# A change to a kernel

A Trainium2 kernel in Tile. Each change is traced through the code before it is run; then its result is given, and at the end why.

## The inputs

From the reference program:

~~~python
D_MODEL = 1024
BATCH = 1
SEQ = 1024
DEPTH = 2
D_INNER = 2 * D_MODEL
D_MLSTM = D_INNER // 2
D_RET = D_INNER - D_MLSTM
N_HEADS_MLSTM = 4
N_HEADS_RET = 4
HD_M = D_MLSTM // N_HEADS_MLSTM
HD_R = D_RET // N_HEADS_RET
CONV_K = 4
CHUNK = 64
EPS = 1e-6
ROPE_BASE = 10000.0
D_IN_PROJ = 5 * D_MLSTM + 2 * N_HEADS_MLSTM + 4 * D_RET
kernel_name = 'hybrid_mlstm_retention_parallel_heads'
_drawn_inputs = setup_inputs
def setup_inputs(seed: int = 0) -> dict:
    key = jax.random.key(seed)
    ks = jax.random.split(key, 16)
    f32 = jnp.float32
    x = jax.random.normal(ks[0], (BATCH, SEQ, D_MODEL), f32)
    c = jax.random.normal(ks[1], (BATCH, D_MODEL), f32)
    offset = jax.random.randint(ks[2], (BATCH, 1), 0, 4096, dtype=jnp.int32)
    positions = offset + jnp.arange(SEQ, dtype=jnp.int32)[None, :]
    w_ada = jax.random.normal(ks[3], (DEPTH, D_MODEL, 3 * D_MODEL), f32) * (0.5 * D_MODEL ** -0.5)
    b_ada = jax.random.normal(ks[4], (DEPTH, 3 * D_MODEL), f32) * 0.02
    norm_g = 1.0 + 0.02 * jax.random.normal(ks[5], (DEPTH, D_MODEL), f32)
    w_in = jax.random.normal(ks[6], (DEPTH, D_MODEL, D_IN_PROJ), f32) * (D_MODEL ** -0.5)
    conv_w = jax.random.normal(ks[7], (DEPTH, CONV_K, 2 * D_MLSTM), f32) * (CONV_K ** -0.5)
    conv_b = jax.random.normal(ks[8], (DEPTH, 2 * D_MLSTM), f32) * 0.02
    b_igate = jax.random.normal(ks[9], (DEPTH, N_HEADS_MLSTM), f32) * 0.1
    b_fgate = (jnp.linspace(3.0, 6.0, N_HEADS_MLSTM, dtype=f32)[None, :]
               + 0.1 * jax.random.normal(ks[10], (DEPTH, N_HEADS_MLSTM), f32))
    gn_m = 1.0 + 0.02 * jax.random.normal(ks[11], (DEPTH, D_MLSTM), f32)
    gn_r = 1.0 + 0.02 * jax.random.normal(ks[12], (DEPTH, D_RET), f32)
    w_out = jax.random.normal(ks[13], (DEPTH, D_INNER, D_MODEL), f32) * (D_INNER ** -0.5)
    final_g = 1.0 + 0.02 * jax.random.normal(ks[14], (D_MODEL,), f32)
    return {'x': x, 'c': c, 'positions': positions, 'w_ada': w_ada, 'b_ada': b_ada,
            'norm_g': norm_g, 'w_in': w_in, 'conv_w': conv_w, 'conv_b': conv_b,
            'b_igate': b_igate, 'b_fgate': b_fgate, 'gn_m': gn_m, 'gn_r': gn_r,
            'w_out': w_out, 'final_g': final_g}
def setup_inputs(seed=0):
    import zlib
    import numpy as np
    out = dict(_drawn_inputs(seed))
    spreads = {}
    factors = {'norm_g': 6.316,
     'conv_b': 64.0,
     'b_igate': 200.0,
     'gn_m': 22.254,
     'gn_r': 8.0,
     'final_g': 24.489}
    for name, (base, spread) in spreads.items():
        noise = np.random.default_rng([zlib.crc32(name.encode()), seed]).standard_normal(out[name].shape)
        drawn = base * np.exp(spread * noise) if base else spread * noise
        out[name] = __import__('jax').numpy.asarray(drawn.astype(out[name].dtype))
    for name, factor in factors.items():
        out[name] = (out[name] * factor).astype(out[name].dtype)
    return out
~~~

## The kernel

This version passes the check below. Parts that the changes do not touch are left out, as marked.

~~~python
import math
from contextlib import ExitStack
import numpy as np
import concourse.bass as bass
import concourse.tile as tile
from concourse import mybir
from concourse.masks import make_identity
from concourse._compat import with_exitstack
F32 = mybir.dt.float32
F32R = mybir.dt.float32r
I32 = mybir.dt.int32
AF = mybir.ActivationFunctionType
# ... lines 13 to 15 left out
P = 128
D = 1024
T = 1024
DEPTH = 2
HD = 256
NH = 4
KT = D // P
HALF = 512
CH = 256
NCH = T // CH
EPS = 1e-6
OFF_MQ, OFF_MK, OFF_MV, OFF_MO, OFF_MZ, OFF_I = 0, 1024, 2048, 3072, 4096, 5120
OFF_RQ, OFF_RK, OFF_RV, OFF_RZ = 5128, 6152, 7176, 8200
MAG_Q = 1.5 * 2.0 ** 17
MAG_I = 1.5 * 2.0 ** 23
# ... lines 31 to 37 stand in the diff
    return t % 2 if t // 2 in WHOLE else 0
def span(j):
    return CH if j in WHOLE else P
GAMMA = [1.0 - 2.0 ** (-5.0 - h) for h in range(NH)]
C_FREQ = 0
C_GS = 1
C_EPS = 9
C_KS = 17
N_CONST = 29
# ... lines 47 to 67 left out
def tile_hybrid_trunk(ctx, tc, x, xt, c, positions, w_ada, b_ada, norm_g, w_in, w_blk, w_val, conv_w, conv_b,
                      b_igate, b_fgate, gn_m, gn_r, w_out, final_g, consts, out):
    nc = tc.nc
    V, A, G, PE, Q = nc.vector, nc.scalar, nc.gpsimd, nc.tensor, nc.sync
    x = x[0]
    out = out[0]
    cst = ctx.enter_context(tc.tile_pool(name="cst", bufs=1))
    big = ctx.enter_context(tc.tile_pool(name="big", bufs=NB))
    wrk = ctx.enter_context(tc.tile_pool(name="wrk", bufs=2))
    dpool = ctx.enter_context(tc.tile_pool(name="dram", bufs=1, space=DRAM))
    pp = ctx.enter_context(tc.tile_pool(name="pp", bufs=4, space=PSUM))
    pa = ctx.enter_context(tc.tile_pool(name="pa", bufs=4, space=PSUM))
    uid = [0]
    def nm(s):
        uid[0] += 1
        return f"{s}_{uid[0]}"
# ... lines 84 to 90 stand in the diff
        return pp.tile([P, 512], F32, tag="x", bufs=2, name=nm("px"))
    def ps_z():
        return pp.tile([P, 512], F32, tag="z", bufs=2, name=nm("pz"))
    turn = [0]
    def ps_p():
        turn[0] ^= 1
        return ps_x() if turn[0] else ps_z()
    def f(ap):
        return ap.bitcast(F32)
    def late(ins):
        tc.keep_in_program_order(ins)
        return ins
    class Later:
        def __getattr__(self, name):
            call = getattr(nc.vector, name)
            return lambda *a, **k: late(call(*a, **k))
    clock = [0]
    pending = []
    def launch(gen, delay=0, last=0):
        uid[0] += 1
        pending.append([clock[0] + delay, uid[0] + last * 1000000, gen])
# ... lines 112 to 122 left out
    def begin(gen):
        launch(gen, next(gen), 1)
# ... lines 125 to 127 left out
    def run_units(gen):
        for _ in gen:
# ... lines 130 to 136 left out
    ones = cst.tile([P, 1], F32, tag="ones", name="ones")
    V.memset(ones, 1.0)
# ... lines 139 to 148 left out
    xdr = [dpool.tile([D, HALF], F32, name=f"xdr{i}") for i in range(2)]
    ndr = [[[dpool.tile([8, 32, HALF], F32, name=f"ndr{l}_{h}_{i}") for i in range(2)] for h in range(8)]
           for l in range(DEPTH)]
    gdr = [[[[dpool.tile([P, HALF], F32, name=f"gdr{l}_{h}_{m}_{i}") for i in range(2)] for m in range(2)]
            for h in range(8)] for l in range(DEPTH)]
    kdr = [[[dpool.tile([HD, HALF], F32, name=f"kdr{l}_{h}_{i}") for i in range(2)] for h in range(8)]
           for l in range(DEPTH)]
    qdr, kfr = ([[[dpool.tile([HD, HALF], F32, name=f"{n}{l}_{h}_{i}") for i in range(2)] for h in range(8)]
                 for l in range(DEPTH)] for n in ("qdr", "kfr"))
    vdr = [[[dpool.tile([2 * CH, HD], F32, name=f"vdr{l}_{h}_{j}") for j in range(NCH)] for h in range(8)]
           for l in range(DEPTH)]
    gbd = [dpool.tile([P, HALF], F32, name=f"gbd{i}") for i in range(2)]
# ... lines 161 to 165 left out
    gsh = [cst.tile([P, 2, KT], F32, tag=f"gsh{l}", name=f"gsh{l}") for l in range(DEPTH)]
# ... lines 167 to 171 left out
    def load_head_rows(l):
# ... lines 173 to 178 left out
        Q.dma_start(bg[0:4, :], b_fgate[l].unsqueeze(1))
        Q.dma_start(bg[32:36, :], b_igate[l].unsqueeze(1))
        return rows, bg
    def ada_cols(l, rows):
        cl = cst.tile([P, P], F32, tag=f"cols{l}", name=f"cols{l}")
        bg = None
        pt = ps_a()
        PE.transpose(pt[:, 0:32], rows[0:32, :], ident[0:32, 0:32])
        V.tensor_copy(cl[:, 0:8], pt[:, 0:8])
        V.tensor_copy(cl[:, 104:128], pt[:, 8:32])
        cols[l] = (cl, bg)
    def head_cols(l, rb):
        rows, bg = rb
        cl = cols[l][0]
        pt = ps_a()
        PE.transpose(pt[:, 0:96], rows[0:96, :], ident[0:96, 0:96])
        V.tensor_copy(cl[:, 8:24], pt[:, 0:16])
        V.tensor_scalar(cl[:, 88:96], pt[:, 80:88], 0.25, None, ALU.mult)
        for m, sign in ((0, 1.0), (1, -1.0)):
            a, b = ((x[:, y:y + 72].rearrange("p (c m) -> p c m", m=2)[:, :, m] for x, y in ((cl, 24), (pt, 16))))
            V.tensor_scalar(a[:, 0:32], b[:, 0:32], sign, None, ALU.mult)
            a, b = ((x[:, y:y + 8].rearrange("p (c m) -> p c m", m=2)[:, :, m] for x, y in ((cl, 96), (pt, 88))))
            V.tensor_scalar(a, b, 0.5 * sign, None, ALU.mult)
        cols[l] = (cl, bg)
# ... lines 203 to 207 left out
        pt = ps_a()
# ... lines 209 to 212 left out
    def finish_gsh(l, k, n, psh, psc):
        cl = cols[l][0]
# ... lines 215 to 233 left out
        for which in range(2):
# ... lines 235 to 238 left out
        acc = wt("acc", 512, NACC)
# ... lines 240 to 248 left out
    def ada_columns_later(l):
        cl = cols[l][0]
        for half in range(2):
# ... lines 252 to 267 left out
        for half in range(2):
# ... lines 269 to 293 left out
    def gate_cols(l, gcol):
        for half in range(2):
# ... lines 296 to 299 left out
            for i in range(4):
                PE.matmul(pt[:, i:i + 1], accs[0][:, i * P:(i + 1) * P], ones, start=True, stop=True)
# ... lines 302 to 304 left out
    def norm_scale(xt, sst, ccs=(0, 1), act_rows=(), rows=range(4)):
        for tt in rows:
            for cc in ccs:
                if tt in act_rows:
                    A.activation(xt[tt][cc], xt[tt][cc], AF.Copy, scale=sst[tt])
# ... lines 310 to 312 left out
        pt = ps_a()
# ... lines 314 to 316 left out
    def norm_evac(l, pt, k, on_act=False):
        hf = wt("acc", 512, NACC)
        if on_act:
            A.activation(hf, pt, AF.Identity, scale=gsh[l][:, 0, k:k + 1], bias=gsh[l][:, 1, k:k + 1])
# ... lines 321 to 329 left out
    def high(r, h=None):
        h = wt("wH", 512, NW, F32R) if h is None else h
        A.copy(h, r)
        return h
    def low(h, r, eng=G):
        lo = wt("R", 512, NR, F32R)
        eng.tensor_tensor(lo, r, f(h), ALU.subtract)
# ... lines 337 to 347 left out
    def half_block(pt, w, hT, half, k0, k1):
        for k in range(k0, k1):
            mm3(pt, w[k], hT[k][half], k == 0, k == KT - 1)
    def proj_units(w, hT, evac):
        for half in range(2):
            pt = ps_p()
            for k0 in (0, 4):
                half_block(pt, w, hT, half, k0, k0 + 4)
                if k0:
                    evac(half, pt)
                yield
    rdr = [[dpool.tile([P, HALF], F32, name=f"rdr{i}{j}") for i in range(2)] for j in range(2)]
    def rotary_tables():
        V = Later()
        c1, c2, c3 = two_pi_split()
        ts = [wt("acc", 512, NACC) for _ in range(3)]
        ang, turn, tmp, rnd, a1, pos = (t[:, i * CH:(i + 1) * CH] for t in ts for i in range(2))
        a2 = ang
        for n in range(4):
            i, cs = n // 2, slice((n % 2) * CH, (n % 2 + 1) * CH)
            if n == 0:
                Q.dma_start(pos.bitcast(I32), positions[0:1, 0:CH].to_broadcast([P, CH]))
                yield 2
            V.tensor_copy(ang, pos.bitcast(I32))
            if n < 3:
                Q.dma_start(pos.bitcast(I32), positions[0:1, (n + 1) * CH:(n + 2) * CH].to_broadcast([P, CH]))
            V.tensor_scalar(ang, ang, kc[:, C_FREQ:C_FREQ + 1], None, ALU.mult)
            V.tensor_copy(a1.bitcast(F32R), ang)
            V.tensor_tensor(a2, ang, a1, ALU.subtract)
# ... lines 377 to 380 left out
            for src, cc in ((a1, c2), (a2, c1), (a1, c1)):
                V.tensor_scalar(tmp, src, cc, None, ALU.mult)
                V.tensor_scalar(rnd, tmp, MAG_I, -MAG_I, ALU.add, ALU.add)
                V.tensor_tensor(tmp, tmp, rnd, ALU.subtract)
# ... lines 385 to 387 left out
            for which, sh, dst in parts:
# ... lines 389 to 391 left out
                V.tensor_tensor(dst, turn, rnd, ALU.subtract)
                yield 1
                V.tensor_scalar(dst, dst, 0.49999994, -0.49999994, ALU.min, ALU.max)
            for which, sh, dst in parts:
                Q.dma_start(rdr[which][i][:, cs], dst)
            yield 1
    def gate_raw(l):
        gr = wt("wgr", KT * 8, 1)
        Q.dma_start(gr.rearrange("p (k g) -> p k g", k=KT),
                    w_in[l, :, OFF_I:OFF_I + 8].rearrange("(k p) g -> p k g", p=P))
        return gr
    def gate_units(gr, hT, pgs):
        wg = (wt("cH", 516, 1, F32R)[:, 0:KT * 36], wt("cL", 516, 1, F32R)[:, 0:KT * 36])
# ... lines 405 to 413 stand in the diff
                mm3(pg[0:36, :], [w[:, k * 36:(k + 1) * 36] for w in wg], hT[k][half], k == 0, k == KT - 1)
            pgs.append(pg)
            yield
    def gate_chain(l, pgs, gt):
        V = Later()
        bg = cols[l][1]
        COL = wt("COL", 8 * 16, 1)
        C4 = COL.rearrange("p (t k h) -> p t k h", t=8, k=4)
        prev = {}
        on4 = ones.to_broadcast([P, 512])
        lfs, lis_, es = [], [], []
        mxs, fbs, lif = wt("q", 1024, 2), wt("q", 1024, 2), wt("kc", 1024, 1)
        for half in range(2):
            pg = pgs[half]
            hs = slice(half * HALF, (half + 1) * HALF)
            fb, li, e = fbs[:, hs], lif[:, hs], wt("dm", 512, 2)
            A.activation(fb[0:4], pg[0:4, :], AF.Identity, bias=bg[0:4, :])
            A.activation(li[32:36], pg[32:36, :], AF.Identity, bias=bg[32:36, :])
            A.activation(e[0:4], fb[0:4], AF.Abs)
            A.activation(e[0:4], e[0:4], AF.Exp, scale=-1.0)
            lfs.append(fb)
            lis_.append(li)
# ... lines 436 to 442 stand in the diff
            lfq = (wt("cf", 516, 1) if half else wt("nd", 516, 1))[:, 0:512]
# ... lines 444 to 450 stand in the diff
            yield 1
            lir, T4, mx = li, wt("cL" if half else "cH", 516, 1)[:, 0:512], mxs[:, half * HALF:(half + 1) * HALF]
            liq, uh = lf, lfq
            V.tensor_scalar(liq[0:4], li[32:36], MAG_Q, -MAG_Q, ALU.add, ALU.add)
            V.tensor_copy(lir[0:4], li[32:36])
            V.tensor_tensor(lir[0:4], lir[0:4], liq[0:4], ALU.subtract)
            G.memset(T4, 0.0)
            V.tensor_tensor(uh[0:4], liq[0:4], bq[0:4], ALU.subtract)
            yield 1
            V.tensor_copy(T4[0:4], uh[0:4])
            V.tensor_tensor(T4[32:36], lir[0:4], br[0:4], ALU.subtract)
# ... lines 462 to 464 left out
            V.tensor_tensor(uh[0:4], bq[0:4], mx[0:4], ALU.add)
            V.tensor_tensor(T4[96:100], uh[0:4], br[0:4], ALU.add)
            Q.dma_start(mdr[l][:, half * HALF:(half + 1) * HALF], mx[0:4])
            prev = {"bq": bq[0:4, 511:512], "br": br[0:4, 511:512], "mx": mx[0:4, 511:512]}
            T4s.append(T4)
            yield 1
        yield 3
        for half in range(2):
# ... lines 473 to 480 left out
        Q.dma_start(M4, mdr[l].rearrange("h (t c) -> h t c", c=P)[:, :, P - 1:P].rearrange("h t o -> o h t")
                    .to_broadcast([P, 4, 8]))
# ... lines 483 to 496 left out
        V.tensor_tensor(wi[:, :, 0:5], M4[:, :, 1:6], peak[:, :, 2:7], ALU.subtract)
        V.tensor_tensor(wi[:, :, 5:6], M4[:, :, 5:6], peak[:, :, 7:8], ALU.subtract)
        V.tensor_tensor(we[:, :, 0:1], low[:, :, 0:1], M4[:, :, 1:2], ALU.subtract)
        V.tensor_tensor(we[:, :, 1:6], low[:, :, 1:6], M4[:, :, 1:6], ALU.subtract)
        V.tensor_tensor(dc, M4[:, :, 1:5], M4[:, :, 2:6], ALU.subtract)
# ... lines 502 to 504 left out
    def gate_z(src, g, sign=1.0):
        th = wt("acc", 512, NACC)
        A.activation(th, src, AF.Tanh, scale=0.5 * sign)
        V.scalar_tensor_tensor(g, th, 1.0, src, ALU.add, ALU.mult)
    def gate_o(src, g, store, sign=1.0):
        th = wt("acc", 512, NACC)
        A.activation(th, src, AF.Tanh, scale=0.5 * sign)
        V.scalar_tensor_tensor(g, th, 1.0, g, ALU.add, ALU.mult)
        late(Q.dma_start(store, g))
    def z_evac(res, m):
        def evac(half, pz):
            res[m][half] = wt("acc", 512, NACC)
            gate_z(pz, res[m][half])
        return evac
    def o_evac(res, m, store):
        def evac(half, po):
            gate_o(po, res[m][half], store[m][half])
        return evac
    def zcol(hg, m):
        return (OFF_MZ if hg < 4 else OFF_RZ) + (hg % 4) * HD + m * P
    def ocol(hg, m):
        return OFF_MO + hg * HD + m * P
    def build_forms(hT, F):
        F.update({"11": [hT[k][0] for k in range(4)], "21": [hT[k][0] for k in range(4, 8)],
             "22": [hT[k][1] for k in range(4, 8)], "U1": [], "U2": [], "U3": [], "U4": []})
        def whole(pair):
            t = wt("acc", 512, NACC)
            V.tensor_tensor(t, f(pair[0]), f(pair[1]), ALU.add)
            return t
        def keep(name, t):
            pair = (bt(F32R), bt(F32R))
            split_to(pair, t)
            F[name].append(pair)
        for k in range(4):
            u1, b12, b22 = whole(hT[k][0]), whole(hT[k][1]), whole(hT[k + 4][1])
            V.tensor_tensor(u1, u1, b12, ALU.subtract)
            u2 = wt("acc", 512, NACC)
            V.scalar_tensor_tensor(u2, u1, -1.0, b22, ALU.mult, ALU.subtract)
            keep("U2", u2)
            keep("U1", u1)
            V.tensor_tensor(b22, b22, b12, ALU.subtract)
            keep("U3", b22)
            yield 1
        yield 4
        for k in range(4):
            u2, u4 = whole(F["U2"][k]), whole(hT[k + 4][0])
            V.scalar_tensor_tensor(u4, u2, -1.0, u4, ALU.mult, ALU.subtract)
            keep("U4", u4)
            yield 1
    POOL_LOW = ("S1", "S3", "a22")
    PRODUCT = {"a11": ("X", "11"), "S1": ("Z", "U1"), "S2": ("X", "U2"), "a12": ("Y", "21"), "S4": ("Z", "22"),
               "S3": ("X", "U3"), "a22": ("X", "U4")}
    VNAMES = ("a12", "a11", "S2", "S1", "S3", "a22", "S4")
    def slot_order(kinds):
        slots, held = [], []
        for j, kind in enumerate(kinds):
            if kind == "v":
                slots += [(j, n, part) for n in VNAMES for part in range(2)]
                continue
            follow = j + 1 < len(kinds) and kinds[j + 1] != "v"
            slots += [(j, "a11", 0), (j, "S1", 0)] + held + [(j, "S2", 0), (j, "a12", 0)]
# ... lines 566 to 568 left out
    class Feeder:
        def __init__(self, now, jobs, slots):
            self.events, self.forms, self.now = [], {}, now
            at = [{} for _ in jobs]
            for t, (j, n, part) in enumerate(slots):
# ... lines 574 to 586 left out
        def quad(self, blk, at, u):
            raw, r, h = {}, {}, {}
            a11, a12, a21, a22 = blk[0][0], blk[0][1], blk[1][0], blk[1][1]
            def ev(t, fn, *args):
                self.events.append((t, lambda: fn(*args)))
# ... lines 592 to 595 left out
            def total(n, one, two):
                raw[n] = raw[one]
                V.tensor_tensor(raw[n], raw[one], raw[two], ALU.add)
# ... lines 599 to 602 left out
            for n, one, two in (("S1", a21, a22), ("S3", a21, a11)):
                ev(at[n] - 8, load, n, one)
                ev(at[n] - 6, add, n, two)
            for n, src in (("a11", a11), ("a12", a12), ("a22", a22)):
                ev(at[n] - 7 + u, load, n, src)
            for n in at:
                if n not in ("S2", "S4"):
                    ev(at[n] - 4 + u, hi, n)
                    ev(at[n] - 2, lo, n, G if n in POOL_LOW else V)
            T2, T4 = at["S2"], at["S4"]
            ev(T2 - 4, total, "S2", "a11", "S1")
            if at["a12"] < T2:
                ev(T2 - 3, total, "S4", "a12", "S2")
            ev(T2 - 4 + u, hi, "S2")
            ev(T2 - 2 - (T4 - T2 < 3), lo, "S2", V)
            if at["a12"] > T2:
                ev(T4 - 3, total, "S4", "S2", "a12")
# ... lines 620 to 623 left out
        def add(feed, j, at):
            blk = [[w_block(l, c, kh) for kh in range(2)] for c in cols2]
            r, h = feed.quad(blk, at, 1)
            feed.forms.update({(j, n): lambda n=n: tiles4(h[n], r[n]) for n in at})
        return add
    def vpair_forms(l, heads):
        def add(feed, j, at):
            got = [feed.quad([[w_val[l, h, kh * 2 + kp] for kh in range(2)] for h in heads], at, 2)
                   for kp in range(2)]
# ... lines 633 to 640 stand in the diff
            if new:
                bank[b] = ps_x() if b == "X" else ps_z()
            for k in range(4):
# ... lines 644 to 662 stand in the diff
        banks, keeps = [{}, {}], [{}, {}]
        def store(part, i, half, src):
            vH, vL = (wt("acc", 512, NACC, F32R) for _ in range(2))
            A.activation(vH, src, AF.Copy, scale=-1.0 if i else 1.0)
            yield 1
            if i:
                V.scalar_tensor_tensor(vL, src, -1.0, f(vH), ALU.mult, ALU.subtract)
            else:
                V.tensor_tensor(vL, src, f(vH), ALU.subtract)
            yield 1
            dst = vdr[l][heads[i]][half * 2 + part].rearrange("(i t p) c -> i p t c", i=2, p=P)
            for o, v in zip(dst, (vH, vL)):
                late(Q.dma_start(o, f(v).rearrange("p (t c) -> p t c", t=2)))
        def product(n, part, w):
            b, form = PRODUCT[n]
            bank, keep = banks[part], keeps[part]
            new = b not in bank
            if new:
                bank[b] = ps_x() if b == "X" else ps_z()
            for t in range(2):
                ts = slice((2 * part + t) * P, (2 * part + t + 1) * P)
                for k in range(4):
                    h = F[form][k]
                    mm3(bank[b][:, t * HD:(t + 1) * HD], (h[0][:, ts], h[1][:, ts]), w[k],
                        new and k == t == 0, k == 3 and t == 1, b != "Y")
            if n == "a12":
                return
            with tc.high_priority():
# ... lines 691 to 699 stand in the diff
                elif n == "S3":
                    V.tensor_tensor(keep["S1"], bank["X"], keep["S1"], ALU.add)
                    launch(store(part, 1, 1, keep["S1"]))
                elif n == "S4":
                    V.tensor_tensor(keep["S2"], bank["Z"], keep["S2"], ALU.add)
                    launch(store(part, 0, 1, keep["S2"]))
                else:
                    launch(store(part, 1, 0, bank["X"]))
        return product
    def z_gate(src, g, sign, store=None):
        th = wt("acc", 512, NACC)
        A.activation(th, src, AF.Tanh, scale=0.5 * sign)
        yield 1
        V.scalar_tensor_tensor(g, th, 1.0, src, ALU.add, ALU.mult)
        if store is not None:
            yield 1
            late(Q.dma_start(store, g))
    def o_gate(src, g, store, sign, wait=0):
        th = wt("acc", 512, NACC)
        A.activation(th, src, AF.Tanh, scale=0.5 * sign)
# ... lines 720 to 722 left out
        late(Q.dma_start(store, g))
    def z_done(store):
        def done(m, half, src):
            launch(z_gate(src, wt("acc", 512, NACC), -1.0 if m else 1.0, store[m][half]))
        return done
    def zo_done(store):
        g, got = {}, {}
        def done(o, half, src):
            got[o, half] = src
            if not o:
                g[half] = wt("acc", 512, NACC)
                launch(z_gate(src, g[half], 1.0))
            if (1 - o, half) in got:
                launch(o_gate(got[1, half], g[half], store[half], -1.0, 1 - o))
        return done
# ... lines 738 to 756 stand in the diff
        yield 1
        V.scalar_tensor_tensor(acc, th, 1.0, acc, ALU.add, ALU.mult)
        yield 1
        spill(acc, l, hg, which, m, half)
    def k_store(src, l, hg, m, half):
        zt = wt("acc", 512, NACC)
        n = HALF - half * CH
        a = n // P
        V.transpose(zt[:, 0:n].rearrange("p (b a c) -> p a b c", a=a, c=32),
                    src[:, 0:n].rearrange("p (a b c) -> p a b c", a=a, c=32))
        late(Q.dma_start(kdr[l][hg][half][m * P:(m + 1) * P, 0:n], zt[:, 0:n]))
    def k_load(l, hg, j):
        half = j // 2
        a = 2 if half else 4
        kr = wt("acc", 512, NACC)
        src = kdr[l][hg][half].rearrange("(b i) t -> i b t", i=32)
# ... lines 773 to 776 left out
    def k_split(kr, hg, j, kt, gt):
        h, ml = hg % 4, hg < 4
        k3 = kr.rearrange("p (b t c) -> p t b c", t=2, c=32)
        kH, kL = bt(F32R), bt(F32R)
        kt[j] = (kH.rearrange("p (a b) -> p a b", a=2), kL.rearrange("p (a b) -> p a b", a=2))
        for tt in range(2):
            if ml:
                s = gt["we"][:, h, 2 * j + tt:2 * j + tt + 1]
            else:
                e = C_KS + 3 * h + (tt if j in WHOLE else 2)
                s = kc[:, e:e + 1]
            dH, dL = (x[:, tt, :].rearrange("p (b c) -> p b c", c=32) for x in kt[j])
            late(A.activation(dH, k3[:, tt], AF.Copy, scale=s))
            late(V.scalar_tensor_tensor(dL, k3[:, tt], s, f(dH), ALU.mult, ALU.subtract))
    def spill(src, l, hg, which, m, half):
        dst = (kfr if which else qdr)[l][hg][half].rearrange("(a p) t -> a p t", p=P)
        if which:
# ... lines 794 to 810 stand in the diff
        def chain(half):
            p0, n1 = got[0, half], got[1, half]
            for m, (one, two, op) in enumerate(((cosT, sinT, ALU.add), (sinT, cosT, ALU.subtract))):
                s, a = wt("acc", 512, NACC), wt("acc", 512, NACC)
                V.tensor_tensor(a, n1, two[half], ALU.mult)
                V.tensor_tensor(s, p0, one[half], ALU.mult)
                V.tensor_tensor(s, s, a, op)
                yield 1
                spill(s, l, hg, which, m, half)
        def done(m, half, src):
            got[m, half] = src
            if (1 - m, half) in got:
                launch(chain(half), 1 - half)
        return done
    def load_rotary(rot):
        for which in range(2):
            for i in range(2):
                t = wt("dm", 512, 2) if which == 0 else wt("nd", 516, 1) if i == 0 else bt()
                Q.dma_start(t[:, 0:HALF], rdr[which][i])
                A.activation(t[:, 0:HALF], t[:, 0:HALF], AF.Sin, scale=2.0 * math.pi)
                rot[which].append(t[:, 0:HALF])
    busy = [False]
    TABLE = ("q0 k0 d0 t0", "", "v0", "Q0 K0 m0 d1", "s0 k1", "S0", "m1 q1 K1", "v1", "Q1", "V001 t1", "S1 k2 q2", "U01",
             "s1 d2 K2", "v2 Q2", "V10 U2 m2", "S2", "t2 d3", "V11 U3 k3", "s2 q3", "v3 K3", "Q3 m3", "V20 U4",
             "S3", "", "V21 U5", "", "", "", "V30", "V31", "")
    RELEASE = 22
    def attention(l, hg, gt):
        h, ml = hg % 4, hg < 4
        W = HD + 2 if ml else HD
        sds = [None] * NCH
        nrm = [None] * NCH
        st = {"state": None, "cf": None}
        qs, kx, kt, vs = ([None] * NCH for _ in range(4))
        raws = {}
        def load_qk(what, j):
            if j < NCH:
                raw = raws[what, j] = wt("acc", 512, NACC)
                dr = kfr if what == "k" else qdr
                Q.dma_start(raw.rearrange("p (a t) -> p a t", a=2),
                            dr[l][hg][j // 2].rearrange("(a p) t -> p a t", p=P)[:, :, (j % 2) * CH:(j % 2 + 1) * CH])
        def split_qk(what, j):
            if j < NCH:
# ... lines 853 to 855 left out
                split_to((t[:, 0:512], t[:, 512:1024]), raw)
        def load_v(j):
            if j < NCH:
                r = ring3[taken[0] % 2]
                taken[0] += 1
                Q.dma_start(f(r[:, :, 0:HD]), vdr[l][hg][j].rearrange("(a p) c -> p a c", p=P))
                vs[j] = (r[:, 0:2], r[:, 2:4])
        dms = {}
        def dm_load(j):
            if ml and j < NCH:
                dm = dms[j] = wt("dm", 512, 2)[:, 0:384]
                Q.dma_start(dm[:, 0:256], mdr[l][h:h + 1, j * CH:(j + 1) * CH].to_broadcast([P, CH]))
                if j in WHOLE:
                    Q.dma_start(dm[:, 256:384], mdr[l][h:h + 1, j * CH + P:(j + 1) * CH].to_broadcast([P, P]))
        def dm_make(j):
            if ml and j < NCH:
                dm = dms[j]
                for tt, (a, b) in enumerate(((0, 256), (256, 384)) if j in WHOLE else ((0, 128), (128, 256))):
                    late(G.affine_select(dm[:, a:b], dm[:, a:b], [[1, b - a]], ALU.is_ge, BIG, base=0, channel_multiplier=-1))
                    late(A.activation(dm[:, a:b], dm[:, a:b], AF.Exp, scale=-1.0, bias=gt["C4"][:, 2 * j + tt, 0, h:h + 1]))
# ... lines 876 to 884 left out
        def scores(j):
            dmat = dms.pop(j) if ml else rmask
            ps = ps_a()
            sd = wt("acc", 512, NACC)
            sc = [gt["eul4"][:, h, 2 * j + tt, 0:1] if ml else
                  kc[:, C_GS + 2 * h + place(2 * j + tt):C_GS + 2 * h + place(2 * j + tt) + 1] for tt in range(2)]
            if j in WHOLE:
# ... lines 892 to 898 left out
                V.scalar_tensor_tensor(sd[:, CH:2 * CH].rearrange("p (a b) -> p a b", a=2), pd, sc[1],
                                       dmat[:, CH:CH + P].unsqueeze(1).to_broadcast([P, 2, P]), ALU.mult, ALU.mult)
                V.tensor_tensor(sd[:, CH:CH + P], sd[:, CH:CH + P], sd[:, CH + P:2 * CH], ALU.add)
                n = CH + P
            else:
# ... lines 904 to 907 left out
                for tt in range(2):
                    m = dmat[:, tt * P:(tt + 1) * P] if ml else dmat[:, 0:P]
                    V.scalar_tensor_tensor(s4[:, tt], p4[:, tt], sc[tt], m.unsqueeze(1).to_broadcast([P, 2, P]),
# ... lines 911 to 919 left out
            A.copy(hi, src)
            G.tensor_tensor(lo, src, f(hi), ALU.subtract)
        def update(tiles):
            j, first = tiles[0] // 2, tiles[0] == 0
            if first:
                st["cf"] = wt("cf", 516, 1).rearrange("p (a b) -> p a b", a=2)
            cf = st["cf"]
# ... lines 927 to 929 left out
            for dt in range(2):
# ... lines 931 to 935 left out
                if first:
                    A.copy(cf[:, dt, 0:W], pu[:, 0:W])
                else:
                    dec = gt["dc"][:, h, tiles[0] - 2:tiles[0] - 1] if ml else float(np.float32(GAMMA[h] ** P))
                    V.scalar_tensor_tensor(cf[:, dt, 0:W], cf[:, dt, 0:W], dec, pu[:, 0:W], ALU.mult, ALU.add)
            st["state"] = new
            yield 1
            A.copy(new[0][:, :, 0:W], cf[:, :, 0:W])
            yield 1
            V.tensor_tensor(new[1][:, :, 0:W], cf[:, :, 0:W], f(new[0][:, :, 0:W]), ALU.subtract)
        def values(j, tts):
            state = st["state"]
# ... lines 948 to 954 stand in the diff
            if j == 0:
                pairs = [(tt, si, 256 if si else tt * P) for tt in tts for si in range(tt + 1)]
                for part in range(2):
                    for tt, si, so in pairs:
                        if tt not in ahead:
                            ahead[tt] = ps_a()
                        for i in range(2 - part):
                            PE.matmul(ahead[tt][:, 0:W], (sH, sL)[part][:, so:so + P], vs[j][i][:, si, 0:W],
                                      start=part + i + si == 0, stop=part == 1 and si == tt)
            for tt in tts:
                pi = None
                if j > 0:
                    pi = ps_a()
                    for part in range(2):
                        for dt in range(2):
                            for i in range(2 - part):
                                PE.matmul(pi[:, 0:W], piece(qs[j], i, dt, tt * P, P),
                                          state[part][:, dt, 0:W], start=part + dt + i == 0,
                                          stop=ml and part + dt == 2)
                    if ml:
                        A.activation(nd3[:, tt, 0:W], pi[:, 0:W], AF.Copy,
                                     scale=gt["wi"][:, h, 2 * j + tt - 2:2 * j + tt - 1])
                acc = not ml and j > 0
# ... lines 978 to 984 left out
                if ml:
                    if j > 0:
                        launch(gather(nd3[:, tt, 0:W], po[:, 0:W]), 1)
                    else:
                        A.copy(nd3[:, tt, 0:W], po[:, 0:W])
                else:
                    src[tt] = nrm[j][:, tt, :]
                    A.copy(src[tt], po[:, 0:HD])
            if not ml:
                launch(normalise(j, tts, src), 1)
            elif tts[-1] == 1:
                launch(normalise(j, (0, 1), [nd3[:, tt, 0:HD] for tt in range(2)]), 1)
        def gather(nd, po):
            V.tensor_tensor(nd, po, nd, ALU.add)
            return
            yield
        def normalise(j, tts, src):
# ... lines 1002 to 1009 left out
            if ml:
                den = st["nd"][:, :, HD]
# ... lines 1012 to 1023 left out
            late(V.scalar_tensor_tensor(nmu, mv3[:, a:b, 0], -1.0, rs, ALU.mult, ALU.mult))
            for i, tt in enumerate(tts):
                late(A.activation(nrm[j][:, tt, :], src[tt], AF.Identity, scale=rs[:, i:i + 1], bias=nmu[:, i:i + 1]))
# ... lines 1027 to 1029 left out
        def finish(j):
            half = j // 2
            z = wt("zt", 512, 1)
            late(V.transpose(z.rearrange("p (b t c) -> p t b c", b=8, c=32), nrm[j].rearrange("p a (b c) -> p a b c", c=32)))
            yield 1
            for tb in range(4):
                src = z[tb * 32:(tb + 1) * 32, :].rearrange("p (b t) -> p b t", b=8)
                o = tb * P + (j % 2) * 64
                late(Q.dma_start(ndr[l][hg][half][:, :, o:o + 64].rearrange("b j t -> j b t"), src))
        krs = {}
        def kt_load(j):
            krs[j] = k_load(l, hg, j)
        def kt_split(j):
            k_split(krs.pop(j), hg, j, kt, gt)
# ... lines 1044 to 1075 left out
    class OutLoads:
# ... lines 1077 to 1079 left out
        def fetch(self, n=1):
            for half, cc, k in self.todo[:n]:
                raw = ring_load(w_out[self.l, k * P:(k + 1) * P, cc * 512:(cc + 1) * 512])
                yr = gr = None
                if cc == 0:
                    hg, ct = k // 2, k % 2
# ... lines 1086 to 1090 left out
        def make(self, n=1):
            for cc, k, raw, yr, gr in self.fetched[:n]:
                if cc == 0:
                    hg, ct = k // 2, k % 2
# ... lines 1095 to 1108 left out
    def out_units(l, half, cc, loads, evac, alone=0):
# ... lines 1110 to 1136 left out
    def column_evac(gcol, xn, sq, keep):
        def evac(half, cc, i, bank):
            ct = cc * 4 + i
# ... lines 1140 to 1152 left out
    def keep_rows(half, xn):
        def keep(ct):
# ... lines 1155 to 1160 left out
        src = xdr[half].rearrange("(g i) (b j) -> b i g j", i=32, j=32)[:, :, cc * 16:(cc + 1) * 16, :]
# ... lines 1162 to 1168 left out
    def row_evac(gb, xnew, ss, done=None, ready=()):
# ... lines 1170 to 1195 left out
        pt = ps_a()
        for i in range(4):
            PE.matmul(pt[:, i:i + 1], sq[:, i * P:(i + 1) * P], ones, start=True, stop=True)
        s = cst.tile([P, 4], F32, tag="nrm", bufs=2, name=nm("s"))
# ... lines 1200 to 1205 left out
        for ct in range(4, KT):
# ... lines 1207 to 1210 left out
        R = bt()
# ... lines 1212 to 1221 left out
    def final_scale(xn, rs, tt, half, fg):
        row = half * 4 + tt
        for cc in range(2):
# ... lines 1225 to 1228 left out
            store = A if row == 7 and cc == 0 else Q
# ... lines 1230 to 1232 left out
        s, rs = (cst.tile([P, 4], F32, tag=t, bufs=2, name=nm(t))[:, 0:1] for t in ("nrm", "nrmr"))
# ... lines 1234 to 1279 left out
    for l in range(DEPTH):
# ... lines 1281 to 1283 left out
        q3 = wt("q", 1024, 2, F32R)
# ... lines 1285 to 1289 left out
        pf = [[None, None] for _ in wf]
        def first(half, k, parts=(0, 1)):
# ... lines 1292 to 1298 left out
            for i, w in enumerate(wf):
                if 1 in parts:
                    PE.matmul(pf[i][half], w[k][0], hL, start=False, stop=k == KT - 1)
        if l == 0:
# ... lines 1303 to 1312 left out
            for step in script.split():
# ... lines 1314 to 1317 left out
                if what in "SQ":
                    half, tt, cc = arg
                    o, xi, acc = wt("acc", 512, NACC), xts[half][tt][cc], xss[half][:, tt, cc:cc + 1]
# ... lines 1321 to 1324 left out
                elif what == "N":
                    rss[arg[0]] = row_rstd(xss[arg[0]], "nrm")
# ... lines 1327 to 1331 left out
                elif what in "Cc":
                    pt, xT[half, k] = xT[half, k], bt()
                    A.copy(xT[half, k], pt) if what == "C" else V.tensor_copy(xT[half, k], pt)
                elif what in "Hh":
                    hT[k][half] = (bt(F32R), bt(F32R))
                    if what == "H":
                        A.activation(hT[k][half][0], xT[half, k], AF.Identity, scale=gain, bias=shift)
                    else:
                        A.copy(hT[k][half][0], hf[half, k])
                elif what in "Ee":
                    hf[half, k] = wt("acc", 512, NACC)
                    if what == "E":
                        A.activation(hf[half, k], xT[half, k], AF.Identity, scale=gain, bias=shift)
                    else:
                        V.tensor_scalar(hf[half, k], xT[half, k], gain, shift, ALU.mult, ALU.add)
                elif what == "U":
                    V.tensor_tensor(hT[k][half][1], hf[half, k], f(hT[k][half][0]), ALU.subtract)
                elif what in "Ff":
                    first(half, k, (int(what == "f"),))
                elif what == "A":
                    g, kk = arg
                    if len(accs) == g:
                        accs.append(bt())
# ... lines 1355 to 1364 left out
                elif what == "W":
                    i, p = arg
                    wsp[i, p] = high(rw[i][p], q3[:, p * 512:(p + 1) * 512] if i == 2 else None)
# ... lines 1368 to 1374 left out
        else:
            for half in range(2):
                for k in range(KT):
# ... lines 1378 to 1381 left out
        for half in range(2):
# ... lines 1383 to 1385 left out
        if l == 0:
            for r in ring3:
                A.activation(r[:, :, HD:HD + 2], ident[:, 0:8].rearrange("p (a c) -> p a c", a=4), AF.Copy, scale=0.0)
                A.copy(r[:, 0:2, HD:HD + 1], rmask[:, 254:256].unsqueeze(2))
        F = {}
        launch(build_forms(hT, F))
        run_units(gate_units(gate_raw(l) if l else vgr, hT, pgs))
        launch(gate_chain(l, pgs, gt), 1)
        if l == 0:
            launch(rotary_tables(), 7)
            ada_cols(1, load_ada_rows(1))
            head_cols(1, load_head_rows(1))
        run_units(proj_units(load_w(l, ocol(0, 1)), hT, o_evac(gp, 1, gdr[l][0])))
        gb = []
# ... lines 1400 to 1406 stand in the diff
            if what == "v":
                return vpair_forms(l, arg)
            if what in "za":
                h = arg[0]
                c = (zcol(h, 0), zcol(h, 1)) if what == "z" else (zcol(h, arg[1]), ocol(h, arg[1]))
                return pair_forms(l, c)
            h, which = arg[0], what == "k"
            c = ((OFF_RK if which else OFF_RQ) if h > 3 else (OFF_MK if which else OFF_MQ)) + h % 4 * HD
            return pair_forms(l, (c, c + P))
        slots = slot_order([what for what, _ in jobs])
        feed = Feeder(-1, [job_forms(j) for j in jobs], slots)
        launch(adaptive(l, gcol, gb), 2 if l else 30)
        def job_product(what, arg):
            h = arg[0]
            if what == "v":
                return vpair_product(l, F, arg)
            if what == "z":
                return pair_product(F, z_done(gdr[l][h]))
            if what == "a":
                return pair_product(F, zo_done(gdr[l][h][arg[1]]))
            which = int(what == "k")
            if h == 4 and not which:
# ... lines 1429 to 1435 stand in the diff
            left[j] = left.get(j, 0) + 1
        for j, n, part in slots:
            if j not in going:
                going[j] = job_product(*jobs[j])
            feed.step()
            if part == 0:
                forms[j] = feed.take(j, n)
            going[j](n, part, forms[j])
            tick()
# ... lines 1445 to 1449 left out
            if left[j] == 0 and jobs[j][0] == "k":
                launch(attention(l, jobs[j][1][0], gt), 4, 1)
        nhT = [[None, None] for _ in range(KT)]
        if l == DEPTH - 1:
            fg = []
            for i in range(2):
                gb.append(bt())
                Q.dma_start(gb[i], gbd[i])
            for cc in range(2):
                t = bt()
                Q.dma_start(t, final_g[cc * 512:(cc + 1) * 512].unsqueeze(0).to_broadcast([P, 512]))
                V.tensor_scalar(t, t, math.sqrt(D), None, ALU.mult)
                fg.append(t)
        for half in range(2):
            if l < DEPTH - 1:
                xn, sq = [None] * KT, bt()
                keep = keep_rows(half, xn)
                evac = column_evac(gcol, xn, sq, keep)
                run_units(out_units(l, half, 0, loads, evac))
                run_units(out_units(l, half, 1, loads, evac, 2 if half else 0))
                launch(norm_later(l + 1, xn, sq, nhT, half, keep, (1, 2, 0) if half else (3, 3, 11)))
                continue
            xn = [[None, None] for _ in range(4)]
            ss = new_ss()
            run_units(out_units(l, half, 0, loads, row_evac(gb, xn, ss)))
            launch(gains_later(xn, fg))
            if half == 0:
                run_units(out_units(l, half, 1, loads, row_evac(gb, xn, ss)))
                launch(final_later(xn, ss, half, fg))
            else:
                ready = []
                launch(residual_later(1, 1, ready))
# ... lines 1482 to 1487 left out
def kernel(**inputs):
# ... lines 1489 to 1496 left out
    laid = {'xt': inputs['x'][0].T, 'w_blk': cols.transpose(0, 4, 1, 3, 2, 5).reshape(DEPTH, 72, 2, P, 512),
            'w_val': vals.reshape(DEPTH, 4, 2, P, 8, HD).transpose(0, 4, 1, 3, 2, 5).reshape(DEPTH, 8, 4, P, 512)}
    for name in _INS:
        a = _np.ascontiguousarray(laid[name] if name in laid else inputs[name])
        arrays[f"in_{name}_dram"] = a
        args.append(nc.dram_tensor(f"in_{name}_dram", a.shape, mybir.dt.from_np(a.dtype), kind="ExternalInput").ap())
    a = shape_constants()
    arrays["in_consts_dram"] = a
    args.append(nc.dram_tensor("in_consts_dram", a.shape, mybir.dt.from_np(a.dtype), kind="ExternalInput").ap())
    for i, (shape, dtype) in enumerate(_OUTS):
        dt = mybir.dt.from_np(_np.dtype(dtype))
        args.append(nc.dram_tensor(f"out_{i}_dram", shape, dt, kind="ExternalOutput").ap())
# ... lines 1509 to 1513 left out
~~~

## The check

Each version is built for the chip and then run in the instruction-level simulator with its race detector on. The run must end, and the outputs must be finite and agree with the reference within bounds. A version can fail by a data race, a semaphore race, a deadlock, NaN or inf, wrong values, a read of memory that it has not written, or a refusal by the build. The simulator fills memory that was never written with NaN and refuses most reads of bytes that still belong to an earlier tile. Tile gives a tile its slot at its first write; tiles of one tag take their slots in the order in which the code first writes them, while other ready work may be reordered; a deadlock over slots is found when the kernel is built.

## Change 1, to the kernel above

~~~diff
--- before.py
+++ after.py
@@ -31,7 +31,7 @@
 BIG = 1e30
 NB = 59
 NACC = 12
-NW = 5
+NW = 6
 NR = 12
 WHOLE = (0, 3)
 def place(t):
@@ -84,7 +84,8 @@
     def bt(dt=F32, n=512):
         return big.tile([P, n], dt, tag="b", name=nm("b"))
     def wt(tag, n, bufs, dt=F32):
-        return wrk.tile([P, n], dt, tag=tag, bufs=bufs, name=nm(tag))
+        t = wrk.tile([P, 516 if tag == "acc" else n], dt, tag=tag, bufs=bufs, name=nm(tag))
+        return t[:, 0:n] if tag == "acc" else t
     def ps_a():
         return pa.tile([P, 512], F32, tag="a", name=nm("pa"))
     def ps_x():
@@ -405,9 +406,10 @@
         gr3 = gr.rearrange("p (k g) -> p k g", k=KT)
         w3 = [w.rearrange("p (k g) -> p k g", k=KT) for w in wg]
         for w in w3:
-            A.activation(w[:, :, 4:32], ones.unsqueeze(1).to_broadcast([P, KT, 28]), AF.Copy, scale=0.0)
+            late(A.activation(w[:, :, 4:32], ones.unsqueeze(1).to_broadcast([P, KT, 28]), AF.Copy, scale=0.0))
         for a, b in ((0, 4), (32, 0)):
-            split_to((w3[0][:, :, a:a + 4], w3[1][:, :, a:a + 4]), gr3[:, :, b:b + 4], V)
+            late(A.copy(w3[0][:, :, a:a + 4], gr3[:, :, b:b + 4]))
+            late(V.tensor_tensor(w3[1][:, :, a:a + 4], gr3[:, :, b:b + 4], f(w3[0][:, :, a:a + 4]), ALU.subtract))
         for half in range(2):
             pg = ps_a()
             for k in range(KT):
@@ -436,7 +438,7 @@
             es.append(e)
         for half in range(2):
             A.activation(es[half][0:4], es[half][0:4], AF.Ln, bias=ones[0:4, 0:1])
-        yield 7
+        yield 12
         T4s = []
         for half in range(2):
             lf, li, e = lfs[half], lis_[half], es[half]
@@ -444,7 +446,7 @@
             V.scalar_tensor_tensor(lf[0:4], lf[0:4], 0.0, e[0:4], ALU.min, ALU.subtract)
             V.tensor_scalar(lfq[0:4], lf[0:4], MAG_Q, -MAG_Q, ALU.add, ALU.add)
             V.tensor_tensor(lf[0:4], lf[0:4], lfq[0:4], ALU.subtract)
-            bq, br = e, wt("zt", 512, 1) if half else wt("n", 512, 1)
+            bq, br = e, wt("zt", 512, 1) if half else wt("acc", 512, NACC)
             yield 1
             V.tensor_tensor_scan(bq[0:4], on4[0:4], lfq[0:4], prev.get("bq", 0.0), ALU.mult, ALU.add)
             V.tensor_tensor_scan(br[0:4], on4[0:4], lf[0:4], prev.get("br", 0.0), ALU.mult, ALU.add)
@@ -633,8 +635,11 @@
             feed.forms.update({(j, n): lambda n=n: [(h[n][:, a * HD:(a + 1) * HD], r[n][:, a * HD:(a + 1) * HD])
                                                     for r, h in got for a in range(2)] for n in at})
         return add
-    def pair_product(F, done, loose=False):
-        bank, keep = {}, {}
+    def pair_product(F, done, loose=False, conv=False):
+        bank, keep, full = {}, {}, {}
+        def halo(n, pt):
+            if conv:
+                V.tensor_copy(full[n][:, 0:3], pt[:, HALF - 3:HALF])
         def product(n, part, w):
             b, form = PRODUCT[n]
             new = b not in bank
@@ -644,19 +649,22 @@
                 mm3(bank[b], w[k], F[form][k], new and k == 0, k == 3, b != "Y")
             with tc.high_priority():
                 if n in ("a11", "S1", "S2"):
-                    keep[n] = wt("acc", 512, NACC)
+                    full[n] = wt("acc", 515, NACC)
+                    keep[n] = full[n][:, 3:515]
                     A.copy(keep[n], bank[b])
                 elif n == "a12":
                     c = keep["a11"] if loose else bank["Y"]
                     V.tensor_tensor(c, bank["Y"], keep["a11"], ALU.add)
+                    halo("S2", c)
                     done(0, 0, c)
                 elif n == "S3":
                     V.tensor_tensor(keep["S1"], bank["X"], keep["S1"], ALU.add)
-                    done(1, 1, keep["S1"])
+                    done(1, 1, full["S1"] if conv else keep["S1"])
                 elif n == "S4":
                     V.tensor_tensor(keep["S2"], bank["Z"], keep["S2"], ALU.add)
-                    done(0, 1, keep["S2"])
+                    done(0, 1, full["S2"] if conv else keep["S2"])
                 else:
+                    halo("S1", bank["X"])
                     done(1, 0, bank["X"])
         return product
     def vpair_product(l, F, heads):
@@ -691,9 +699,8 @@
                 if n == "a11":
                     c = wt("acc", 512, NACC)
                     A.copy(c, bank["X"])
-                    V.tensor_tensor(bank["Y"], bank["Y"], c, ALU.add)
-                    launch(store(part, 0, 0, bank["Y"]))
-                    del bank["Y"]
+                    V.tensor_tensor(c, bank["Y"], c, ALU.add)
+                    launch(store(part, 0, 0, c))
                 elif n in ("S1", "S2"):
                     keep[n] = wt("acc", 512, NACC)
                     A.copy(keep[n], bank[b])
@@ -738,19 +745,17 @@
     def split_to(dst, src, eng=G):
         A.copy(dst[0], src)
         eng.tensor_tensor(dst[1], src, f(dst[0]), ALU.subtract)
-    def conv_chain(l, hg, which, m, half, pt, halo):
+    def conv_chain(l, hg, which, m, half, pt):
         cl = cols[l][0]
         ct = which * 8 + hg * 2 + m
         acc = wt("acc", 512, NACC)
-        A.activation(acc, pt, AF.Identity, bias=cl[:, 8 + ct:9 + ct], scale=cl[:, 72 + ct:73 + ct])
-        if half == 0:
-            V.tensor_copy(halo, pt[:, HALF - 3:HALF])
+        o = 3 * half
+        A.activation(acc, pt[:, o:o + HALF], AF.Identity, bias=cl[:, 8 + ct:9 + ct], scale=cl[:, 72 + ct:73 + ct])
         yield 1
         for d in range(1, 4):
             wcol = cl[:, 24 + 16 * (3 - d) + ct:25 + 16 * (3 - d) + ct]
-            V.scalar_tensor_tensor(acc[:, d:], pt[:, 0:HALF - d], wcol, acc[:, d:], ALU.mult, ALU.add)
-            if half:
-                V.scalar_tensor_tensor(acc[:, 0:d], halo[:, 3 - d:3], wcol, acc[:, 0:d], ALU.mult, ALU.add)
+            e = 0 if half else d
+            V.scalar_tensor_tensor(acc[:, e:], pt[:, o + e - d:o + HALF - d], wcol, acc[:, e:], ALU.mult, ALU.add)
         yield 1
         th = wt("acc", 512, NACC)
         A.activation(th, acc, AF.Tanh, scale=0.5)
@@ -794,17 +799,16 @@
             k_store(src, l, hg, m, half)
         late(Q.dma_start(dst[m], src))
     def conv_done(l, hg, which):
-        halos = [wt("halo", 3, 4) for _ in range(2)]
-        late = []
+        late_one = []
         def one(m, half, src, delay=0):
-            launch(conv_chain(l, hg, which, m, half, src, halos[m]), delay)
+            launch(conv_chain(l, hg, which, m, half, src), delay)
         def done(m, half, src):
             if m and half:
-                late.append(src)
+                late_one.append(src)
                 return
             one(m, half, src)
             if m:
-                one(1, 1, late[0], 1)
+                one(1, 1, late_one[0], 1)
         return done
     def rot_done(l, hg, which, cosT, sinT):
         got = {}
@@ -948,7 +952,7 @@
             sH, sL = sds[j]
             if tts[0] == 0:
                 st["nd"] = wt("nd", 516, 1).rearrange("p (a b) -> p a b", a=2) if ml else None
-                nrm[j] = st["nd"][:, :, 0:HD] if ml else wt("n", 512, 1).rearrange("p (a b) -> p a b", a=2)
+                nrm[j] = st["nd"][:, :, 0:HD] if ml else wt("nd", 516, 1)[:, 0:512].rearrange("p (a b) -> p a b", a=2)
             nd3 = st["nd"]
             src = {}
             ahead = {}
@@ -1400,7 +1404,7 @@
         gcol = gsh[0][:, 0, :]
         rot = [[], []]
         plan = ("v45 v67 z4 q4 k4 z5 q5 k5 v01 q6 k6 q7 z6 k7 q0 a10 k0 v23 q1 k1 a11 q2 k2 q3 a20 k3 z7 a21 a30 a31",
-                "v45 q4 k4 z4 q5 k5 v67 q6 k6 z5 q7 k7 v01 q0 k0 z6 a10 q1 k1 v23 q2 k2 a11 q3 k3 a20 z7 a21 a30 a31")[l]
+                "v45 z4 q4 k4 q5 k5 v67 q6 k6 z5 q7 k7 v01 q0 k0 z6 a10 q1 k1 v23 q2 k2 a11 q3 k3 a20 z7 a21 a30 a31")[l]
         jobs = [(w[0], [int(d) for d in w[1:]]) for w in plan.split()]
         def job_forms(job):
             what, arg = job
@@ -1429,7 +1433,7 @@
                 load_rotary(rot)
             if h > 3:
                 return pair_product(F, rot_done(l, h, which, *rot), True)
-            return pair_product(F, conv_done(l, h, which))
+            return pair_product(F, conv_done(l, h, which), conv=True)
         going, forms, left = {}, {}, {}
         loads = OutLoads(l)
         for j, n, part in slots:
~~~

### Trace

1. Hunks in order.
- `NW` 5 to 6: one more "wH" slot of 512 x 4 B.
- `wt`: "acc" tiles become 516 wide and are returned as a view `t[:, 0:n]`.
- `gate_units`: zeroing and split wrapped in `late`, `split_to` inlined on A and V.
- `gate_chain`: `yield 7` becomes `yield 12`; `br` of half 0 moves from "n" to "acc".
- `pair_product`: `conv` flag, `full[n]` of 515 columns, `keep[n] = full[n][:, 3:515]`, `halo` copies.
- `vpair_product` a11: the sum goes to `c` in SBUF; `del bank["Y"]` removed.
- `conv_chain`: halo tile removed, offsets `o`, `e`.
- `conv_done`: tag "halo" removed, a list renamed.
- `values`: retention `nrm[j]` moves from "n" to "nd" (bufs 1).
- `plan` for l=1: `z4` moves before `q4 k4`.
- `job_product`: `conv=True` for heads 0 to 3.

2. SBUF growth per partition. "wH" adds 2048 B. "acc" goes from 2048 B to 2064 B, at most 2080 B when padded to 32 B, so 12 x 32 = 384 B. Both printed users of "n" are gone, which frees 2048 B unless a left-out line uses it; "halo" (4 small slots) goes too. Net growth is about 0.3 KiB. The total cannot be formed from the printed lines.

3. Conv arithmetic. Half 0: `o = 0`, `e = d`, so `acc[:, d:]` takes `pt[:, 0:512-d]`, as before. Half 1: `o = 3`; the activation reads `pt[:, 3:515]`, which is `keep`. With `e = 0`, d=1 reads `pt[:, 2:514]`, d=2 `pt[:, 1:513]`, d=3 `pt[:, 0:512]`, each 512 wide. For d=3, `acc[0]` takes column 0, which is first-half column 509; the old code took `halo[:, 0]`, also 509. For d=1, `acc[0]` takes column 2, i.e. 511. The indices agree.

4. Who writes `full[n][:, 0:3]` before the read? `halo("S2", c)` in a12 copies columns 509:512 of the (0,0) result, after the add, and (0,1) is `full["S2"]`. `halo("S1", bank["X"])` in a22 copies from the (1,0) result into `full["S1"]`, the (1,1) source. The printed start of `slot_order` puts a11, S1, S2 before a12, so `full["S2"]` exists; the place of S4 is left out. S3 may precede a22, but `done(1, 1, ...)` only appends to `late_one`, and the chain is launched from `done(1, 0, ...)`, one line after `halo("S1", ...)`. The old chain needed the half-0 result first as well. Each copy has one PSUM input and an SBUF output on VectorE, which is legal. `full["a11"][:, 0:3]` is never written and never read. For non-conv jobs only `keep` is passed on. This closes.

5. `wt("acc", 512, NACC, F32R)` views: `rearrange("p (t c) -> p t c", t=2)` and `bitcast` act on 512 contiguous elements, and `keep` starts at byte 12, a multiple of 4. Alignment holds.

6. Does the missing `del bank["Y"]` matter? `VNAMES` gives a12 first, and `PRODUCT` maps only a12 to "Y", so `new` is never asked again for "Y". `V.tensor_tensor(c, bank["Y"], c, ALU.add)` has one PSUM input. The bank is now released earlier, after one read. The store holds `c` for two more ticks beside `vH`, `vL`: one more "acc" slot of 12.

7. `gate_units`: the inlined pair equals `split_to(..., V)`: copy to high, then source minus high. Columns 0:4, 4:32 and 32:36 of each group are still written. `late` changes order only.

8. `br` on "acc". It is written by the half-0 scan, read into `T4[32:36]` and `T4[96:100]`, and last read as `prev["br"]` by the half-1 scan, about five ticks later. All readers are in `gate_chain`. A later "acc" writer waits for a slot only if all 12 slots are held, but its first write also keeps its place in the tag's code order behind this scan. `rotary_tables` holds 3 from tick 7, and `build_forms` has ended near tick 12. The half-1 scan needs "zt" and "cf", as before. No cycle appears in the printed lines, although `Later` pins the order on VectorE.

9. The "nd" tag has one slot. Its users: `lfq` of half 0 in `gate_chain`, the mLSTM `st["nd"]`, the retention `nrm[j]` (new), and `load_rotary`: `wt("nd", 516, 1) if i == 0` for `which == 1`, i.e. `sinT[0]`. Can retention attention obtain the slot while `sinT[0]` is live?

10. `load_rotary(rot)` runs once per layer, under `if h == 4 and not which`, at job q4. `rot_done(l, h, which, *rot)` is used for every q and k job with h > 3, and `chain(0)` reads `sinT[0]` in `V.tensor_tensor(a, n1, two[half], ...)` for m=0 and as `one[half]` for m=1. The tile is therefore live from q4 until the chain of k7. It is released only after all its accessors.

11. `launch(attention(l, jobs[j][1][0], gt), 4, 1)` starts head 4 four ticks after k4 ends. In layer 0 the jobs after k4 are z5 q5 k5 v01 q6 k6 q7 z6 k7. A pair job has 7 products, one slot each; a v job has 14. The jobs between k4 and k7 have 7+7+7+14+7+7+7+7 = 63 products, so about that many ticks lie between the two. The first values step is "V001" at index 9 of `TABLE`, about 13 ticks after k4, during q5 or k5. The dispatch of the table and the `busy` gate are left out. Before the change retention took "n" there, so "nd" was free of retention; the mLSTM heads follow k7 in both plans.

12. At V001, `A.copy(src[tt], po[:, 0:HD])` is the first write of `nrm[0]` and needs the "nd" slot, which needs k7's chain. Is this only a delay that the scheduler can absorb? `po` holds an "a" bank and head 4 stalls with its tiles held: `sds`, `ring3`, `kt`, and "acc" tiles loaded ahead for q, k and k-transposes. `normalise` holds `late(V.scalar_tensor_tensor(nmu, ...))` and `late(A.activation(nrm[j]...))`, which depend on that copy and are kept in program order. `finish(0)` ends in `late(Q.dma_start(ndr...))`, and later `spill` and `store` DMAs of q6, k6, v01, q7 are `late(Q.dma_start(...))` on the same queue.

13. The cycle follows from tag order. Head 4's later steps write "acc" tiles (`sd` in `scores(2)`, `scores(3)`, split outputs). `values(1, ...)` takes a second "nd" tile, and `ring3` has two entries (`taken[0] % 2`), so `load_v(3)` and the `update` steps stall behind stalled values steps. Instructions in program order behind them cannot issue, and their "acc" tiles are not freed. The jobs up to k7 need 3 `keep` tiles and 8 chain tiles each, far more than 12, first written in code order after the stalled ones. k7's chain cannot run, so `sinT[0]` is never released. In layer 1 the plan has the same shape: k4, then q5 k5 v67 q6 k6 z5 q7 k7.

14. Weighing. Steps 3 to 8 close. Step 2 leaves a small chance of a space refusal, since the total is unknown. Steps 9 to 13 give a wait that does not depend on timing: the only "nd" slot is held by the rotary sine table until k7, while head 4's attention asks for it some 50 ticks earlier and blocks ordered work that k7 needs. The forecast is a deadlock over slots, found when the kernel is built.

Verdict before the run: it deadlocks (chance of passing: 7 in 100).

### Result

The version deadlocked.

~~~text
DeadlockException: Deadlock detected!
Tile dm_1644_7393 (needed by I-7394, InstDMACopy from kernel.py::871) is waiting for a slot of tag 'dm' of pool 'wrk' (bufs=2); all of that tag's slots are held by dm_489_2672, dm_490_2675.
Tile nd_678_3476 (needed by I-3488, InstTensorCopy from kernel.py::996) is waiting for a slot of tag 'nd' of pool 'wrk' (bufs=1); all of that tag's slots are held by nd_491_2678.
Tile R_766_3787 (needed by I-3788, InstTensorTensor from kernel.py::337) is waiting for a slot of tag 'R' of pool 'wrk' (bufs=12); all of that tag's slots are held by R_700_3550, R_701_3552, R_724_3641, R_725_3643, R_726_3645, R_729_3672, R_731_3676, R_732_3678, R_734_3682, R_761_3775, R_763_3779, R_764_3783.
If the tiles on a line above must be live at the same time, raise bufs= for their tag or give some of them another tag.
  line 1513, in kernel: with tile.TileContext(nc, schedule_with_timeline_sim=True) as tc:
~~~

## Trying a fix

Steps 9, 10 and 12 found this fault: `nd_678_3476`, wanted by the copy at line 996, waits on `nd_491_2678`, the sine table of `load_rotary`. The `dm` line shows its cosine tables. A repair must separate their tags; the sixth "wH" slot can hold the sine without new space.

~~~diff
--- before.py
+++ after.py
@@ -830,5 +830,5 @@
         for which in range(2):
             for i in range(2):
-                t = wt("dm", 512, 2) if which == 0 else wt("nd", 516, 1) if i == 0 else bt()
+                t = wt("dm", 512, 2) if which == 0 else wt("wH", 512, NW) if i == 0 else bt()
                 Q.dma_start(t[:, 0:HALF], rdr[which][i])
                 A.activation(t[:, 0:HALF], t[:, 0:HALF], AF.Sin, scale=2.0 * math.pi)
~~~

"nd" then serves only the gate chain and the normalised values, whose uses follow one another like the old "n" tiles. The sine takes one of six "wH" slots until k7, leaving the five that the passing version had, and no bytes are added. The weight halves written before it are read by products that need no sine. The added "acc" holders and retention sharing "nd" with the gate chain remain the main risk of a second deadlock. Chance of passing: 74 in 100.

The patched version passed the check.

The pass confirms that moving `sinT[0]` off "nd" ends the deadlock and that five remaining "wH" slots suffice until k7; the forecast's second deadlock did not appear. The patched version was not run on a chip. The patch cures the fault and keeps every hunk of change 1, giving up the sixth "wH" slot from q4 to k7. That the other "wH" tiles tolerate this, and that the remaining uses of "nd" follow one another, rested partly on left-out lines, and no hunk was tested alone. The sentence "A repair must separate their tags" is too strict: the message also offers a larger `bufs=`, here a second "nd" slot, which costs space and was not tried.

## Why change 1 failed

The rule comes from the code and the message: tiles that must be live together cannot share a one-slot tag. Before the change retention's `nrm[j]` was on the tag "n", which in the printed lines it shared only with `br` of half 0 in `gate_chain`, so the rotary sine could stay in "nd" while head 4's attention ran. The mLSTM `st["nd"]` shared "nd" with the sine safely because heads 0 to 3 follow k7 in both plans.

On a chip. The build stops while the instructions are being ordered, so no program exists and nothing reaches a chip.

The trace in hindsight. Steps 9, 10 and 12 decided it. Step 13 guessed the ring that closes the cycle, "their "acc" tiles are not freed"; the message names "R" (12 slots, here written in `low`) and lists no "acc" wait. Two of its details are false. The split outputs are not "acc" tiles: `split_qk` writes a tile 1024 wide, and `k_split` writes `bt` tiles. The count of 3 `keep` and 8 chain tiles does not hold for each job: a retention k job adds four `zt` tiles in `k_store`, and v01 takes its "acc" tiles in `vpair_product` and `store`. Steps 11 to 13 rested on the left-out table dispatch and `busy` gate, step 4 on the left-out place of S4. The patched version keeps the whole change, `NW = 6` and `br` on "acc" included, and edits only `load_rotary`. Its pass settles steps 3 to 8 for the check, and also the space total that step 2 left open, since the patch adds no bytes.

To carry over. When a change moves a tile onto another pool tag, list every other tile of that tag with its first write and last use along the job plan, and check that no more than `bufs` of them must be live at once; long-lived tables such as `sinT[0]` are the ones to look for.
